# Retention output projection moved to the seven-product block scheme, with its operands, gate reloads and buffer lifetimes rearranged

A Trainium2 kernel in Tile, reviewed for correctness before it was run.

## The reference

~~~python
import math
import jax, jax.numpy as jnp
from jax import lax
import numpy as np
D_MODEL = 1024
BATCH = 1
SEQ = 128
DEPTH = 1
DEC_BATCH = 1
DEC_SEQ = 512
PAST_LEN = 256
GRID_W = 64
CHUNK = 128
N_RET_HEADS = 4
RET_DK = D_MODEL // 8
RET_DV = D_MODEL // 4
RET_QK = N_RET_HEADS * RET_DK
RET_V = N_RET_HEADS * RET_DV
N_SG_GROUPS = 4
SG_WIDTH = D_MODEL
SG_GROUP = SG_WIDTH // N_SG_GROUPS
D_FF = ((8 * D_MODEL // 3 + 127) // 128) * 128
N_MOD = 9
ROPE_THETA = 10000.0
EPS = 1e-6
IN_SIZES = (RET_QK, RET_QK, RET_V, RET_V, SG_WIDTH, SG_WIDTH, 2 * D_MODEL)
IN_WIDTH = sum(IN_SIZES)
IN_SPLITS = tuple(int(s) for s in np.cumsum(IN_SIZES)[:-1])
kernel_name = "hybrid_retention_gmlp_diffusion_step"
def _rms(x, g):
    xf = x.astype(jnp.float32)
    y = xf * lax.rsqrt(jnp.mean(xf * xf, axis=-1, keepdims=True) + EPS)
    return (y * g.astype(jnp.float32)).astype(x.dtype)
def _swiglu(h, w1, w2):
    a, b = jnp.split(h @ w1, 2, axis=-1)
    return (jax.nn.silu(a) * b) @ w2
def _axial_rope(L):
    rows = L // GRID_W
    r = jnp.repeat(jnp.arange(rows), GRID_W).astype(jnp.float32)
    col = (jnp.arange(rows * GRID_W) % GRID_W).astype(jnp.float32)
    nf = RET_DK // 4
    freqs = ROPE_THETA ** (-jnp.arange(nf, dtype=jnp.float32) / nf)
    ang = jnp.concatenate([r[:, None] * freqs, col[:, None] * freqs], axis=-1)
    return jnp.cos(ang), jnp.sin(ang)
def _apply_rope(x, cos, sin):
    half = RET_DK // 2
    x1, x2 = x[..., :half], x[..., half:]
    return jnp.concatenate([x1 * cos - x2 * sin, x1 * sin + x2 * cos], axis=-1)
def _retention_chunkwise(q, k, v, log_g, S0):
    B, H, L, _ = q.shape
    n = L // CHUNK
    idx = jnp.arange(CHUNK, dtype=jnp.float32)
    diff = idx[:, None] - idx[None, :]
    causal = diff >= 0
    dmask = jnp.where(causal, jnp.exp(log_g[:, None, None] * jnp.where(causal, diff, 0.0)), 0.0)
    q_dec = jnp.exp(log_g[:, None] * (idx + 1.0))[..., None]
    k_dec = jnp.exp(log_g[:, None] * (CHUNK - 1.0 - idx))[..., None]
    chunk_dec = jnp.exp(log_g * CHUNK)[:, None, None]
    def to_chunks(t):
        return t.reshape(B, H, n, CHUNK, t.shape[-1]).transpose(2, 0, 1, 3, 4)
    def step(S, qkv):
        qc, kc, vc = qkv
        scores = jnp.einsum('bhid,bhjd->bhij', qc, kc) * dmask
        o = (jnp.einsum('bhij,bhje->bhie', scores, vc)
             + jnp.einsum('bhid,bhde->bhie', qc * q_dec, S))
        S = S * chunk_dec + jnp.einsum('bhjd,bhje->bhde', kc * k_dec, vc)
        return S, o
    S, o = lax.scan(step, S0, (to_chunks(q), to_chunks(k), to_chunks(v)))
    o = o.transpose(1, 2, 0, 3, 4).reshape(B, H, L, v.shape[-1])
    return o, S
def _mixer(h, rope, S0f, S0b, w_in, decay_logit, g_ret, w_ret_br, g_sg, b_sg, w_sp, b_sp, w_sg_br, w_out):
    B, L, _ = h.shape
    z = h @ w_in
    q, k, v, g, u, vs, gates = jnp.split(z, IN_SPLITS, axis=-1)
    def heads(t, d):
        return t.reshape(B, L, N_RET_HEADS, d).transpose(0, 2, 1, 3).astype(jnp.float32)
    qh = heads(q, RET_DK) * (RET_DK ** -0.5)
    kh = heads(k, RET_DK)
    vh = heads(v, RET_DV)
    if rope is not None:
        qh = _apply_rope(qh, *rope)
        kh = _apply_rope(kh, *rope)
    log_g = jax.nn.log_sigmoid(decay_logit.astype(jnp.float32))
    of, Sf = _retention_chunkwise(qh, kh, vh, log_g[0], S0f.astype(jnp.float32))
    flip = lambda t: jnp.flip(t, axis=2)
    ob, Sb = _retention_chunkwise(flip(qh), flip(kh), flip(vh), log_g[1], S0b.astype(jnp.float32))
    r = of + flip(ob)
    mu = jnp.mean(r, axis=-1, keepdims=True)
    rc = r - mu
    r = rc * lax.rsqrt(jnp.mean(rc * rc, axis=-1, keepdims=True) + EPS)
    r = r.transpose(0, 2, 1, 3).reshape(B, L, RET_V) * g_ret.astype(jnp.float32)
    ret_out = (jax.nn.silu(g.astype(jnp.float32)) * r).astype(h.dtype) @ w_ret_br
    u = jax.nn.gelu(u)
    vsf = jax.nn.gelu(vs).astype(jnp.float32)
    vm = jnp.mean(vsf, axis=-1, keepdims=True)
    vc_ = vsf - vm
    vsn = vc_ * lax.rsqrt(jnp.mean(vc_ * vc_, axis=-1, keepdims=True) + EPS)
    vsn = (vsn * g_sg.astype(jnp.float32) + b_sg.astype(jnp.float32)).astype(h.dtype)
    n = L // CHUNK
    vsn = vsn.reshape(B, n, CHUNK, N_SG_GROUPS, SG_GROUP)
    sp = jnp.einsum('gij,bnjgc->bnigc', w_sp, vsn) + b_sp.T[:, :, None]
    sg_out = (u * sp.reshape(B, L, SG_WIDTH)) @ w_sg_br
    gate_r, gate_s = jnp.split(jax.nn.sigmoid(gates), 2, axis=-1)
    y = (gate_r * ret_out + gate_s * sg_out) @ w_out
    return y, Sf, Sb
def _layer(x, mod, rope, S0f, S0b, g_norm, w_ffn1_in, w_ffn1_out, w_in, decay_logit, g_ret, w_ret_br,
           g_sg, b_sg, w_sp, b_sp, w_sg_br, w_out, w_ffn2_in, w_ffn2_out):
    mo = lambda i: mod[:, i][:, None, :]
    hh = _rms(x, g_norm[0]) * (1 + mo(1)) + mo(0)
    x = x + 0.5 * mo(2) * _rms(_swiglu(hh, w_ffn1_in, w_ffn1_out), g_norm[1])
    hh = _rms(x, g_norm[2]) * (1 + mo(4)) + mo(3)
    y, Sf, Sb = _mixer(hh, rope, S0f, S0b, w_in, decay_logit, g_ret, w_ret_br, g_sg, b_sg, w_sp, b_sp, w_sg_br, w_out)
    x = x + mo(5) * _rms(y, g_norm[3])
    hh = _rms(x, g_norm[4]) * (1 + mo(7)) + mo(6)
    x = x + 0.5 * mo(8) * _rms(_swiglu(hh, w_ffn2_in, w_ffn2_out), g_norm[5])
    return x, Sf, Sb
def setup_inputs(seed: int = 0) -> dict:
    key = jax.random.key(seed)
    ks = jax.random.split(key, 24)
    nrm = lambda k, s, sc=1.0: jax.random.normal(k, s, jnp.float32) * sc
    D = D_MODEL
    base_logit = jnp.log(2.0 ** (5.0 + jnp.arange(N_RET_HEADS, dtype=jnp.float32)) - 1.0)
    return {
        "x_prompt": nrm(ks[0], (BATCH, SEQ, D)),
        "x_sample": nrm(ks[1], (DEC_BATCH, DEC_SEQ, D)),
        "state_ret_fwd": nrm(ks[2], (DEC_BATCH, DEPTH, N_RET_HEADS, RET_DK, RET_DV), 0.3),
        "state_ret_bwd": nrm(ks[3], (DEC_BATCH, DEPTH, N_RET_HEADS, RET_DK, RET_DV), 0.3),
        "c": nrm(ks[4], (DEC_BATCH, D)),
        "c_ctx": nrm(ks[5], (D,)),
        "w_ada": nrm(ks[6], (DEPTH, D, N_MOD * D), 0.3 * D ** -0.5),
        "b_ada": nrm(ks[7], (DEPTH, N_MOD * D), 0.1),
        "g_norm": 1.0 + nrm(ks[8], (DEPTH, 6, D), 0.1),
        "w_ffn1_in": nrm(ks[9], (DEPTH, D, 2 * D_FF), D ** -0.5),
        "w_ffn1_out": nrm(ks[10], (DEPTH, D_FF, D), D_FF ** -0.5),
        "w_in": nrm(ks[11], (DEPTH, D, IN_WIDTH), D ** -0.5),
        "ret_decay_logit": base_logit[None, None, :] + nrm(ks[12], (DEPTH, 2, N_RET_HEADS), 0.1),
        "g_ret": 1.0 + nrm(ks[13], (DEPTH, RET_V), 0.1),
        "w_ret_br": nrm(ks[14], (DEPTH, RET_V, D), RET_V ** -0.5),
        "g_sg": 1.0 + nrm(ks[15], (DEPTH, SG_WIDTH), 0.1),
        "b_sg": nrm(ks[16], (DEPTH, SG_WIDTH), 0.02),
        "w_sp": nrm(ks[17], (DEPTH, N_SG_GROUPS, CHUNK, CHUNK), CHUNK ** -0.5),
        "b_sp": 1.0 + nrm(ks[18], (DEPTH, N_SG_GROUPS, CHUNK), 0.1),
        "w_sg_br": nrm(ks[19], (DEPTH, SG_WIDTH, D), SG_WIDTH ** -0.5),
        "w_out": nrm(ks[20], (DEPTH, D, D), D ** -0.5),
        "w_ffn2_in": nrm(ks[21], (DEPTH, D, 2 * D_FF), D ** -0.5),
        "w_ffn2_out": nrm(ks[22], (DEPTH, D_FF, D), D_FF ** -0.5),
    }
def reference(x_prompt, x_sample, state_ret_fwd, state_ret_bwd, c, c_ctx, w_ada, b_ada, g_norm,
              w_ffn1_in, w_ffn1_out, w_in, ret_decay_logit, g_ret, w_ret_br, g_sg, b_sg, w_sp, b_sp,
              w_sg_br, w_out, w_ffn2_in, w_ffn2_out):
    yp = x_prompt
    ys = x_sample
    Bp = x_prompt.shape[0]
    Bs = x_sample.shape[0]
    rope = _axial_rope(x_sample.shape[1])
    zero_state = jnp.zeros((Bp, N_RET_HEADS, RET_DK, RET_DV), jnp.float32)
    new_f, new_b = [], []
    for l in range(DEPTH):
        lw = (g_norm[l], w_ffn1_in[l], w_ffn1_out[l], w_in[l], ret_decay_logit[l], g_ret[l], w_ret_br[l],
              g_sg[l], b_sg[l], w_sp[l], b_sp[l], w_sg_br[l], w_out[l], w_ffn2_in[l], w_ffn2_out[l])
        mod_ctx = (jax.nn.silu(c_ctx)[None, :] @ w_ada[l] + b_ada[l]).reshape(1, N_MOD, D_MODEL)
        mod_lat = (jax.nn.silu(c) @ w_ada[l] + b_ada[l]).reshape(Bs, N_MOD, D_MODEL)
        yp, Sf, Sb = _layer(yp, mod_ctx, None, zero_state, zero_state, *lw)
        new_f.append(Sf)
        new_b.append(Sb)
        ys, _, _ = _layer(ys, mod_lat, rope, state_ret_fwd[:, l], state_ret_bwd[:, l], *lw)
    new_state_ret_fwd = jnp.stack(new_f, axis=1).astype(x_prompt.dtype)
    new_state_ret_bwd = jnp.stack(new_b, axis=1).astype(x_prompt.dtype)
    return (yp, ys, new_state_ret_fwd, new_state_ret_bwd)
_first_inputs = setup_inputs
def setup_inputs(seed=0):
    import zlib
    import numpy as np
    out = dict(_first_inputs(seed))
    spreads = {}
    factors = {'state_ret_fwd': 64.0,
     'state_ret_bwd': 64.0,
     'g_ret': 23.926,
     'g_sg': 23.026,
     'b_sg': 64.0,
     'b_sp': 24.67}
    for name, (base, spread) in spreads.items():
        noise = np.random.default_rng([zlib.crc32(name.encode()), seed]).standard_normal(out[name].shape)
        drawn = base * np.exp(spread * noise) if base else spread * noise
        out[name] = __import__('jax').numpy.asarray(drawn.astype(out[name].dtype))
    for name, factor in factors.items():
        out[name] = (out[name] * factor).astype(out[name].dtype)
    return out
_narrow_inputs = setup_inputs
def setup_inputs(seed=0):
    out = dict(_narrow_inputs(seed))
    wider = {'g_ret': 5.5, 'g_sg': 5.5, 'b_sg': 10.04, 'b_sp': 5.5}
    for name, times in wider.items():
        mean = out[name].mean()
        out[name] = (mean + times * (out[name] - mean)).astype(out[name].dtype)
    return out
_drawn_inputs = setup_inputs
def setup_inputs(seed=0):
    import zlib
    import numpy as np
    out = dict(_drawn_inputs(seed))
    spreads = {}
    factors = {}
    for name, (base, spread) in spreads.items():
        noise = np.random.default_rng([zlib.crc32(name.encode()), seed]).standard_normal(out[name].shape)
        drawn = base * np.exp(spread * noise) if base else spread * noise
        out[name] = __import__('jax').numpy.asarray(drawn.astype(out[name].dtype))
    for name, factor in factors.items():
        out[name] = (out[name] * factor).astype(out[name].dtype)
    return out
~~~

## The kernel before

This version passed the check below.

Parts that the change does not touch are left out, as marked.

~~~python
from collections import deque
from contextlib import ExitStack
import numpy as np
import concourse.bass as bass
import concourse.tile as tile
from concourse import mybir
from concourse._compat import with_exitstack
F32 = mybir.dt.float32
F32R = mybir.dt.float32r
I32 = mybir.dt.int32
BF16 = mybir.dt.bfloat16
AF = mybir.ActivationFunctionType
ALU = mybir.AluOpType
PSUM = bass.MemoryType.PSUM
P = 128
KT = 8
T = 640
HT = T // 2
NA = 384
LAT = 512
DFF = 2816
NF = DFF // P
PARTS1 = ((0, 5), (5, 10), (10, 16), (16, 22))
PARTS2 = ((0, 4), (4, 8), (8, 12), (12, 15), (15, 18), (18, 22))
NH = 4
NCK = 5
EPS = 1e-6
NAHEAD = 5
RING = 5
RAW = 3
PEP = (0, 1, 2, 4, 7)
COLS = {"A": (0, NA), "B": (NA, T)}
GROUPS = {"A": ((0, NA, 0),), "B": ((NA, LAT, 0), (LAT, T, 1))}
@with_exitstack
def hybrid_kernel(ctx, tc, xT, wada, smalls, win1, wout1, wgrp, wmix, win2, wout2,
# ... lines 36 to 39 left out
    const = ctx.enter_context(tc.tile_pool(name="const", bufs=1))
    ring = ctx.enter_context(tc.tile_pool(name="ring", bufs=1))
    stat = ctx.enter_context(tc.tile_pool(name="stat", bufs=1))
    nrm = ctx.enter_context(tc.tile_pool(name="nrm", bufs=1))
    pm = ctx.enter_context(tc.tile_pool(name="pm", bufs=5, space=PSUM))
    px = ctx.enter_context(tc.tile_pool(name="px", bufs=3, space=PSUM))
    dram = ctx.enter_context(tc.tile_pool(name="dram", bufs=1, space=bass.MemoryType.DRAM))
    V, A, G, PE, SP = nc.vector, nc.scalar, nc.gpsimd, nc.tensor, nc.sync
    def r32(ap):
        return ap.bitcast(F32)
    src, steps, last = [], [], []
    def plain(ap, w, j, where=None):
        steps.append(("plain", len(src), w, j, where))
        last.append(len(steps) - 1)
        src.append((ap, w))
    def seven(apa, apb):
        for n in range(7):
            steps.append(("seven", len(src), n))
        last.extend([len(steps) - 1] * 2)
        src.extend([(apa, KT * P), (apb, KT * P)])
    def ffn_order(win, wout, parts, defer, split):
        for p, (f0, f1) in enumerate(parts):
            for f in range(f0, f1):
                if f >= split:
                    seven(win[2 * f], win[2 * f + 1])
                    continue
                for ab in range(2):
                    plain(win[2 * f + ab], KT * P, P)
            for m in range(KT):
                where = None if defer else "half"
                if p == len(parts) - 1:
                    if defer:
                        where = None if m < 3 else "wx" if m >= 6 else m - 3
                plain(wout[m, :, f0 * P:f1 * P], (f1 - f0) * P, P, where)
    ffn_order(win1, wout1, PARTS1, True, NF)
    for g in range(6):
        for u in range(4):
            plain(wgrp[g, u], KT * P, 512)
    for i in (36, 37, 38, 39):
        plain(wmix[i], KT * P, P)
    for j in range(0, 16, 2):
        i = 24 + j if j < 8 else j - 8
        seven(wmix[i], wmix[i + 1])
    for i in range(0, KT, 2):
        seven(wmix[9 + 2 * i], wmix[11 + 2 * i])
    for i in range(0, KT - 4, 2):
        seven(wmix[32 + i], wmix[33 + i])
    for i in [8 + 2 * m for m in range(KT)] + list(range(40, 56)):
        where = None
        if i >= 48 + RING:
            where = "wx" if i == 48 + RING else i - 51
        if i == 50:
            stop2 = len(steps)
        plain(wmix[i], KT * P, P, where)
    ahead2 = len(steps) + NAHEAD
    ffn_order(win2, wout2, PARTS2, False, PARTS2[0][1])
    steps[ahead2] = steps[ahead2][:4] + ("wx",)
    more_raw = next(s[1] for s in steps if s[0] == "seven")
    raws, parts_, wts = {}, {}, {}
    state = {"dma": 0, "prep": 0, "hi": 0, "add": 0, "use": 0, "hfree": False, "cap": NAHEAD, "half": None, "stop": stop2}
    def load(upto):
        while state["dma"] < min(upto, state["cap"], len(src)):
            i = state["dma"]
            if i >= NAHEAD and last[i - RAW - (i >= more_raw + RAW)] >= state["prep"]:
                return
            ap, w = src[i]
            if i == more_raw + RAW and "sv" not in state:
                return
            if RAW <= i < NAHEAD:
                raw = F1_tiles[5 - NAHEAD + i]
            elif i >= more_raw and (i - more_raw) % (RAW + 1) == RAW:
                raw = state["sv"].tile([P, KT * P], F32, tag="raw", name=f"raw{i}", bufs=1)
            else:
                raw = ring.tile([P, KT * P], F32, tag="raw", name=f"raw{i}", bufs=RAW)
            SP.dma_start(raw[:, :w], ap)
            raws[i] = raw
            state["dma"] += 1
    owners = []
    def ring_free(i):
        if steps[i][0] == "plain" and steps[i][4] not in (None, "half"):
            return state["hfree"] or steps[i][4] == "wx"
        if state["half"] is not None and (steps[i][0] == "seven" or steps[i][4] == "half"):
            return True
        return len(owners) < RING or not any(x in wts for x in owners[-RING])
    def ring_pair(name):
        owners.append([])
        return [ring.tile([P, KT * P], F32R, tag="w" + x, name=f"w{x}{name}", bufs=RING) for x in ("hi", "lo")]
    def half_slot(i, w):
# ... lines 128 to 130 left out
        else:
            pair, o, state["half"] = state["half"], 512, None
        owners[-1].append(i)
        return [x[:, o:o + w].rearrange("p (k j) -> p k j", j=P) for x in pair]
    S7 = {"add": (None, "V", "V", None, "V", None, "V"), "lo": ("V",) * 7}
    def do_add(i):
        kind, r, *more = steps[i]
        if kind == "plain":
            w, j, _ = more
            parts_[i] = raws.pop(r)[:, :w].rearrange("p (k j) -> p k j", j=j)
# ... lines 141 to 143 left out
        a11, a12, a21, a22 = wa[:, :512], wa[:, 512:], wb[:, :512], wb[:, 512:]
        def add(dst, x, y):
            ENG[S7["add"][n]].tensor_tensor(dst, x, y, op=ALU.add)
            return dst
        if n == 0:
            s = a11
        elif n == 1:
            s = state["s1"] = add(state["sv"].tile([P, 512], F32, tag="s1", name=f"s1_{i}", bufs=1), a21, a22)
        elif n == 2:
            s = state["s2"] = add(state["sv"].tile([P, 512], F32, tag="s2", name=f"s2_{i}", bufs=1), state["s1"], a11)
# ... lines 154 to 163 left out
    def do_hi(i):
        kind, _, *more = steps[i]
        if kind == "seven":
            hi, lo = half_slot(i, 512)
        else:
            w, j, where = more
            view = lambda t: t[:, :w].rearrange("p (k j) -> p k j", j=j)
            if where == "half":
                hi, lo = half_slot(i, w)
            elif where is None:
                state["half"] = None
                hi, lo = map(view, ring_pair(i))
                owners[-1].append(i)
            elif where == "wx":
                hi = view(state["wx"].tile([P, KT * P], F32R, tag="wxh", name=f"whi{i}", bufs=state["nwx"]))
                lo = view(state["wx"].tile([P, KT * P], F32R, tag="wxl", name=f"wlo{i}", bufs=state["nwx"]))
            else:
                hi, lo = (t[:, :w // P, where * P:(where + 1) * P] for t in (HH, HL))
        A.copy(hi, parts_[i])
        wts[i] = (hi, lo)
    def do_lo(i, eng=None):
        kind, *_, n = steps[i]
        hi, lo = wts[i]
        eng = ENG[S7["lo"][n]] if kind == "seven" else V
        eng.tensor_tensor(lo, parts_.pop(i), r32(hi), op=ALU.subtract)
    def ready(i):
        kind, r, *_ = steps[i]
        load(len(src))
        return r in raws and (kind == "plain" or r + 1 in raws and "sv" in state)
    def stream(upto, eng=None):
        while state["prep"] < min(upto, len(steps)):
            load(len(src))
            i = state["prep"]
            if i == state["hi"] and steps[i][0] == "plain" and isinstance(steps[i][4], int) and not state["hfree"]:
                return
            if i == state["add"]:
# ... lines 200 to 206 left out
    def flow(i, ahead=7):
        n = state["stop"]
        stream(i + 1)
        load(len(src))
        while state["add"] < min(i + ahead + 3, n) and ready(state["add"]):
            a = steps[state["add"]]
            if a[0] == "seven" and a[2] == 6 and state["prep"] <= state["add"] - 3:
                break
            do_add(state["add"])
            state["add"] += 1
        while state["hi"] < min(i + ahead + 2, state["add"]) and ring_free(state["hi"]):
            do_hi(state["hi"])
            state["hi"] += 1
        while state["prep"] < min(i + ahead + 1, state["hi"]):
            do_lo(state["prep"])
            state["prep"] += 1
    def take(ahead=2, eng=None):
# ... lines 224 to 226 left out
        return wts.pop(i)
    def take7(i=None):
        if i is None:
            i = state["use"]
# ... lines 231 to 233 left out
    cst = const.tile([P, P + 4], F32, name="cst")
    ident, dv = cst[:, 0:P], cst[:, P:P + 4]
    ones = const.tile([P, P], F32, name="ones")
    V.memset(ones, 1.0)
    mods = const.tile([P, 2, 72], F32, name="mods")
    small = const.tile([P, 168], F32, name="small")
# ... lines 240 to 243 left out
    sv = const.tile([P, 2, 6, KT], F32, name="sv")
    vst = const.tile([P, NCK, 2, 6], F32, name="vst")
    vmv = const.tile([P, NCK, 2], F32, name="vmv")
    vrs = const.tile([P, NCK], F32, name="vrs")
    vnm = const.tile([P, NCK], F32, name="vnm")
    F0 = stat.tile([P, KT, T], F32, name="F0")
    f1_cm = tc.tile_pool(name="pf1", bufs=1)
    F1 = f1_cm.__enter__().tile([P, KT, T], F32, name="F1")
    dec_cm = tc.tile_pool(name="dec", bufs=1)
    dec = dec_cm.__enter__()
    Dm = dec.tile([P, NH, P], F32, name="Dm")
    Gfb = dec.tile([P, NH, 2, P], F32, name="Gfb")
    kdv = dec.tile([P, NH, 2], F32, name="kdv")
    gC = dec.tile([P, 2 * NH], F32, name="gC")
    F1_tiles = [F1.rearrange("p k t -> p (k t)")[:, i * 1024:(i + 1) * 1024] for i in range(5)]
    HH = stat.tile([P, KT, T], F32R, name="HH")
    HL = stat.tile([P, KT, T], F32R, name="HL")
    xscr = dram.tile([P, KT, T], F32, name="xscr")
    gscr = dram.tile([2, KT, P, T], F32, name="gscr")
    def newton_rsqrt(pool, dst, src, scale, tag):
        n = dst.shape[-1]
        s = (3.0 / 8.0) ** 0.5
        v = pool.tile([P, 8], F32, tag="nv", name=f"nv{tag}", bufs=2)[:, :n]
        y = pool.tile([P, 8], F32, tag="ny", name=f"ny{tag}", bufs=2)[:, :n]
        t = pool.tile([P, 8], F32, tag="nt", name=f"nt{tag}", bufs=2)[:, :n]
        V.tensor_scalar(v, src, -s * scale, -s * EPS, op0=ALU.mult, op1=ALU.add)
        V.tensor_scalar(y.bitcast(I32), v.bitcast(I32), -0.5, 519955797.0, op0=ALU.mult, op1=ALU.add)
        V.tensor_tensor(t, y, y, op=ALU.mult)
# ... lines 272 to 275 left out
        V.scalar_tensor_tensor(t, t, 1.25 / s, t, op0=ALU.add, op1=ALU.mult)
        V.scalar_tensor_tensor(dst, t, 1.875, y, op0=ALU.add, op1=ALU.mult)
    def mm3(ps, w, h, ks, c0, c1, kk0=0, start=None, stop=None):
        whi, wlo = w
        hh, hl = h
        for n, k in enumerate(ks):
            wc = kk0 + n
            first = (n == 0) if start is None else (start and n == 0)
# ... lines 284 to 293 left out
    class Norm:
        def __init__(self, pool, part, tag):
# ... lines 296 to 298 left out
            self.acc = pool.tile([P, self.n], F32, tag="acc" + part, name=f"acc{tag}", bufs=1)
            self.terms = [self.acc]
            self.k = 0
            self.R = None
        def square(self, src, sq=None):
            if self.k == 0:
                sq = self.acc
# ... lines 306 to 310 left out
        def add(self, sq, eng):
            if eng is PE:
                self.terms.append(sq)
            elif eng == "at once":
                if self.R is None:
                    self.R = px.tile([P, 512], F32, tag="px", name=f"cs{self.tag}")
# ... lines 317 to 326 left out
        def colsum(self, cs=None):
# ... lines 328 to 332 left out
            if cs is None:
                cs = px.tile([P, 512], F32, tag="px", name=f"cs{self.tag}")
# ... lines 335 to 339 left out
        def rsqrt(self):
            nb = self.n // P
            self.rs = self.pool.tile([P, 4], F32, tag="rs", name=f"rs{self.tag}", bufs=2)[:, :nb]
# ... lines 343 to 346 left out
    def ntmp(pool, n, name):
        return pool.tile([P, NA], F32, tag="ntmp", name=name, bufs=5)[:, :n]
# ... lines 349 to 373 left out
    def ada_load(upto):
        while adas["dma"] < min(upto, 72):
# ... lines 376 to 378 left out
            else:
                wa = pa.tile([P, 1024], F32, tag="wa", name=f"wa{d}", bufs=WA)
# ... lines 381 to 383 left out
    def ada_lat(t):
        jk = pa.tile([P, 1024], BF16, tag="junk", name=f"junk{t}", bufs=1)
        V.tensor_tensor_reduce(out=jk, in0=adas[t], in1=cb[:, 0, :], scale=1.0, scalar=0.0,
                               op0=ALU.mult, op1=ALU.add, accum_out=mods[:, 0, ADA[t]:ADA[t] + 1])
    def ada_ctx(t):
        jk = pa.tile([P, 1024], BF16, tag="junk", name=f"junkc{t}", bufs=1)
# ... lines 390 to 402 left out
    ADA = [c * 8 + k for k in range(8) for c in (1, 0)] + list(range(16, 72))
    NORM_OF = {1: 0, 2: 1, 4: 2, 5: 3, 7: 4, 8: 5}
# ... lines 405 to 419 left out
    class Boundary:
        def __init__(self, X, Y, SRC, kt, accumulate, si, sn, mn, tag, spill=None, out=None, pre=()):
            self.X, self.Y, self.SRC, self.kt, self.accumulate = X, Y, SRC, kt, accumulate
            self.si, self.sn, self.mn, self.tag, self.spill, self.out, self.pre = si, sn, mn, tag, spill, out, pre
# ... lines 424 to 519 left out
    ENG = {"V": V, "G": G, "A": A, "P": PE, "T": "at once", "s": True}
    H = (HH, HL)
    nb = T - NA
    def psum(name):
        return pm.tile([P, 512], F32, tag="pm", name=name)
    def ffn(opener, Y, tag, lead, bgs, parts, defer=False):
# ... lines 526 to 532 left out
        def blockB(f, j, w, later=False, free=False):
            psB = (px if free else pm).tile([P, 512], F32, tag="px" if free else "pm", name=f"pB{tag}{f}")
            def one():
                mm3(psB[:, 0:nb], w[0], H, range(KT), NA, T)
            def two():
# ... lines 538 to 587 left out
    def right_forms(pool, h, TH, TL, tag):
# ... lines 589 to 592 left out
        def make(k):
            t = {}
            def block(name, kk, c, eng):
                def go():
                    t[name] = pool.tile([P, HT], F32, tag="b" + name, name=f"b{name}{tag}{k}", bufs=2 if name in ("11", "21") else 1)
                    eng.tensor_tensor(t[name], r32(hh[:, kk, c * HT:(c + 1) * HT]), r32(hl[:, kk, c * HT:(c + 1) * HT]), op=ALU.add)
                return go
            def form(n, f, to, x, y, eng):
                def go():
                    a, b = t[x], t[y]
                    if f:
# ... lines 604 to 619 left out
        return [at(0, 0), right[0], right[1], at(q, 0), right[2], right[3], at(q, 1)], todo
    def pair7(name, forms, out):
        X, Yb, Z = {}, {}, {}
        t = {}
# ... lines 624 to 663 left out
    def ffn7(HID, Y, tag, lead, open_forms, tasks, parts):
        hh, hl = HID
        ws, pss, finish = lead
        NE = len(ws)
# ... lines 668 to 716 left out
        for j in range(f1 - f0):
# ... lines 718 to 726 left out
            psB = (px if j == 0 else pm).tile([P, 512], F32, tag="px" if j == 0 else "pm", name=f"pB{tag}{j}")
# ... lines 728 to 740 left out
        class Gated:
            def __init__(self, j):
                self.j = j
            def c11(self, s):
# ... lines 745 to 775 left out
    WA = 2
    NWA = 12
# ... lines 778 to 812 left out
    def decays(pool, dst):
        e = pool.tile([P, 8], F32, name="lg_e")
        z = pool.tile([P, 8], F32, name="lg_z")
        z2 = pool.tile([P, 8], F32, name="lg_z2")
        acc = pool.tile([P, 8], F32, name="lg_acc")
        lg = pool.tile([P, 8], F32, name="lg")
# ... lines 819 to 849 left out
        QS = float(P) ** -0.5
# ... lines 851 to 854 left out
    with ExitStack() as es:
        ada_cm = tc.tile_pool(name="ada", bufs=1, side="right")
        pa = ada_cm.__enter__()
        st_cm = tc.tile_pool(name="start", bufs=1)
        st = st_cm.__enter__()
        cb = pa.tile([P, 2, 1024], F32, name="cb")
        dst = pa.tile([P, 4, P], F32, name="dst")
        sums = st.tile([P, 1024], F32, name="sums")
        st_tiles = [st.tile([P, 1024], F32, name=f"st{i}") for i in range(NWA - WA - 2)]
# ... lines 864 to 869 left out
        pes = [px.tile([P, 512], F32, tag="px", name=f"adaps{i}") for i in range(2)]
# ... lines 871 to 904 left out
        def o_m(k):
# ... lines 906 to 911 left out
            V.scalar_tensor_tensor(sv[:, :, 0, k], m[:, 1], 1.0, gn[:, 0, k:k + 1].to_broadcast([P, 2]), op0=ALU.add, op1=ALU.mult)
        def o_h(k, act=True):
            hfs[k] = h_pre(nrm, "A", nxA.R, F0, k, 0, 0, "f0", act)
        def o_b(k, act=False):
# ... lines 916 to 929 left out
        OPS = {
# ... lines 931 to 966 left out
        def open_hidden():
            st_cm.__exit__(None, None, None)
            p = es.enter_context(tc.tile_pool(name="ffn1", bufs=1, reuse_waits="tile"))
            return p, (p.tile([P, 6, T], F32R, name="hidh1"), p.tile([P, 6, T], F32R, name="hidl1"))
# ... lines 971 to 973 left out
        state["wx"] = es.enter_context(tc.tile_pool(name="wx1", bufs=1, side="right", reuse_waits="tile"))
# ... lines 975 to 996 left out
    mix_cm = tc.tile_pool(name="mix1", bufs=1, reuse_waits="tile")
    ph = mix_cm.__enter__()
    rp = ph.tile([P, 2, 4, 64], F32, name="rp")
    SP.dma_start(rp, rope)
    def head_evac(h):
        vs = {}
        def go(c, ps):
            if not vs:
                vs["qk"] = ph.tile([P, NCK, 256], F32, tag="qk", name=f"qk{h}", bufs=1)
            A.copy(vs["qk"][:, c, :], ps[:, :256])
            vh, vl = vs[c] = [ph.tile([P, 256], F32R, tag="v" + x, name=f"v{x}{h}{c}", bufs=8) for x in "hl"]
# ... lines 1008 to 1018 left out
    def head_tasks(h, v):
        t = {}
        qkv = v["qk"]
        def s_rope():
            st = t["st"] = ph.tile([P, 2, 256], F32, tag="st0", name=f"st0_{h}", bufs=1)
# ... lines 1024 to 1035 left out
            t["qkT"] = ph.tile([P, NCK, 2, P], F32, tag="qkT", name=f"qkT{h}", bufs=1)
        def s_kd():
            hi, lo = t["kd"] = [ph.tile([P, NCK, 2, P], F32R, tag=f"kd{i}", name=f"kd{h}{i}", bufs=1) for i in range(2)]
# ... lines 1039 to 1042 left out
        def s_tr(cs):
            def go():
                ps = px.tile([P, 512], F32, tag="px", name=f"tr{h}{cs[0]}")
# ... lines 1046 to 1050 left out
        def s_qs():
            qs = t["qs"] = ph.tile([P, 2, 4, P], F32, tag="qs", name=f"qs{h}", bufs=1)
# ... lines 1053 to 1055 left out
        def s_sc(cs):
            def go():
                if "sT" not in t:
                    t["sT"] = [ph.tile([P, NCK, P], F32R, tag=f"sT{i}", name=f"sT{h}{i}", bufs=1) for i in range(2)]
                ps = px.tile([P, 512], F32, tag="px", name=f"sc{h}{cs[0]}")
# ... lines 1061 to 1070 left out
        def s_st(pairs):
            def go():
                if "S" not in t:
                    t["S"] = ph.tile([P, 2, 3, 256], F32, tag="S", name=f"S{h}", bufs=1)
                S = t["S"]
                ps = px.tile([P, 512], F32, tag="px", name=f"ds{h}{pairs[0]}")
# ... lines 1077 to 1090 left out
        def s_pv(cs):
            def go():
                if "rn" not in t:
                    t["rn"] = r32(ph.tile([P, NCK, 256], F32R, tag="kd0", name=f"rn{h}", bufs=1))
                ps = px.tile([P, 512], F32, tag="px", name=f"pv{h}{cs[0]}")
# ... lines 1096 to 1104 left out
                st6 = ph.tile([P, 2, 6], F32, tag="st6", name=f"st6{h}{cs[0]}", bufs=2)
                mv = ph.tile([P, 2, 2], F32, tag="mv", name=f"mv{h}{cs[0]}", bufs=2)
# ... lines 1107 to 1109 left out
                rs = ph.tile([P, 2], F32, tag="rs2", name=f"rs{h}{cs[0]}", bufs=2)
                newton_rsqrt(ph, rs[:, :n], mv[:, :n, 1], 1.0, f"pv{h}{cs[0]}")
                for i, c in enumerate(cs):
                    V.tensor_scalar(t["rn"][:, c, :], ps[:, i * 256:(i + 1) * 256], mv[:, i, 0:1], rs[:, i:i + 1],
                                    op0=ALU.subtract, op1=ALU.mult)
            return go
        def s_rt(cs):
            def go():
                n = len(cs)
                ps = px.tile([P, 512], F32, tag="px", name=f"rt{h}{cs[0]}")
                for a in range(2):
                    for i, c in enumerate(cs):
                        o = (a * n + i) * P
                        PE.transpose(ps[:, o:o + P], t["rn"][:, c, a * P:(a + 1) * P], ident)
                A.copy(F0[:, 2 * h:2 * h + 2, cs[0] * P:(cs[-1] + 1) * P], ps[:, :2 * n * P].rearrange("p (a t) -> p a t", a=2))
            return go
        def pause():
            pass
# ... lines 1128 to 1132 left out
    def group(g, evac):
# ... lines 1134 to 1137 left out
        for u in range(4):
            w = w0 if u == 0 and w0 else take7() if g == 5 else take(eng=V)
            for c in range(done if u == 0 else 0, NCK):
                for k in (2 * u, 2 * u + 1):
# ... lines 1142 to 1146 left out
    for h in range(NH):
        vs, move = head_evac(h)
        if h == 0:
            b1.lead["E"] = lambda c: move(c, pg0[c])
            b1.run(B1B)
        else:
            group(h, move)
        bg.extend(head_tasks(h, vs))
    VS = F1.rearrange("p k t -> p (k t)").rearrange("p (c f) -> p c f", c=NCK)
    def vs_evac(j):
        def go(c, ps):
            o = VS[:, c, j * 512:(j + 1) * 512]
            A.activation(o, ps, AF.Gelu_apprx_tanh)
            V.bn_stats(vst[:, c, j, :], o)
        return go
    def purge():
        for i in [i for i in wts if i < state["use"]]:
            del wts[i]
    tail = {}
    def close_heads():
        mix_cm.__exit__(None, None, None)
        dec_cm.__exit__(None, None, None)
        pool = ctx.enter_context(tc.tile_pool(name="tail", bufs=1, side="right", reuse_waits="tile"))
        state["sv"] = ctx.enter_context(tc.tile_pool(name="sv", bufs=1, side="right", reuse_waits="tile"))
        tail["R"] = [pool.tile([P, KT * T], F32R, name=x) for x in ("R2", "R3")]
        tail["cm"] = tc.tile_pool(name="ft1", bufs=1, side="right", reuse_waits="tile")
        tail["forms"], todo = right_forms(tail["cm"].__enter__(), H, *tail["R"], "h")
        bg.extend(todo)
        rate["n"] = 2
    group(4, vs_evac(0))
    purge()
    state["hfree"] = False
    bg.append(close_heads)
    group(5, vs_evac(1))
    def one(w, src, name, mid=None):
        psA = pm.tile([P, 512], F32, tag="pm", name=name + "A")
        mm3(psA[:, :NA], w, src, range(KT), 0, NA)
        if mid:
            mid()
        psB = pm.tile([P, 512], F32, tag="pm", name=name + "B")
        mm3(psB[:, :nb], w, src, range(KT), NA, T)
        return psA[:, :NA], psB[:, :nb]
    def ln_stats():
# ... lines 1190 to 1193 left out
    def ln_step(f, c):
        def go():
            o = VS[:, c, f * 512:(f + 1) * 512]
            A.activation(o, o, AF.Identity, bias=vnm[:, c:c + 1], scale=vrs[:, c:c + 1])
        return go
    ln_stats()
    forms_left = list(bg)
    bg.clear()
    for n, x in enumerate([ln_step(f, c) for f in range(2) for c in range(NCK)]):
        bg.extend([*forms_left[2 * n:2 * n + 2], x])
    bg.extend(forms_left[20:])
    stores = deque()
    for m in range(KT - 4, KT):
        g1 = one(take7(), H, f"gr{m}", lambda: bgrun(4))
        for i, part in enumerate("AB"):
            c0, c1 = COLS[part]
            s = ntmp(nrm, c1 - c0, f"tg{m}{part}")
            A.activation(s, g1[i], AF.Sigmoid)
            stores.append((gscr[1, m, :, c0:c1], s))
            if len(stores) > 2:
                SP.dma_start(*stores.popleft())
        bgrun(4)
    bgrun(len(bg))
    bg.extend(lambda x=x: SP.dma_start(*x) for x in stores)
    tail["cm"].__exit__(None, None, None)
    forms, (R2, R3) = tail["forms"], tail["R"]
    Z = tuple(x.rearrange("p (k t) -> p k t", k=KT) for x in (R2, R3))
    held = []
    def sevens(items):
        for name, out in items:
            q = pair7(name, forms, out)
            q[0]()
            bgrun()
            for f in held:
                f()
                bgrun()
            for f in q[1:5]:
                f()
                bgrun()
            held[:] = q[5:]
    halves = (slice(0, HT), slice(HT, T))
    class Gate:
        def __init__(self, m, func):
            self.m, self.func = m, func
        def dst(self, n, h, s):
            if s is None:
                s = ntmp(nrm, HT, f"c21{self.func}{self.m}")
            return s
        def block(self, n, h, s, src, scale):
            d = self.dst(n, h, s)
            A.activation(d, src, self.func, scale=scale)
            self.then(self.m + n, halves[h], d)
        def c11(self, s):
            self.block(0, 0, s, s, 1.0)
        def c21(self, ps):
            self.block(1, 0, None, ps, -1.0)
        def c22(self, s):
            self.block(1, 1, s, s, -1.0)
        def c12(self, s):
            self.block(0, 1, s, s, 1.0)
    class Ret(Gate):
        def then(self, m, h, d):
            V.scalar_tensor_tensor(F0[:, m, h], F0[:, m, h], gret_s[:, m:m + 1], d, op0=ALU.mult, op1=ALU.mult)
    class Stored(Gate):
        def __init__(self, m, i):
            super().__init__(m, AF.Sigmoid)
            self.i = i
        def then(self, m, h, d):
            bg.append(lambda: SP.dma_start(gscr[self.i, m, :, h], d))
    with tc.tile_pool(name="mix2", bufs=1, side="right", reuse_waits="tile") as ph:
        wsp_s = ph.tile([P, 4, P], F32, name="wsp_s")
        bsp_s = ph.tile([P, 4, P], F32, name="bsp_s")
        rw = ph.tile([P, 4, P], F32, name="rw")
        SP.dma_start(wsp_s, wsp)
        SP.dma_start(bsp_s, bsp.partition_broadcast(P))
        def row_sums():
            ps = px.tile([P, 512], F32, tag="px", name="rowsum")
            PE.matmul(ps, lhsT=ones, rhs=wsp_s.rearrange("p g i -> p (g i)"), start=True, stop=True)
            A.copy(rw.rearrange("p g i -> p (g i)"), ps)
        class Gelu(Gate):
            def __init__(self, m):
                super().__init__(m, AF.Gelu_apprx_tanh)
                self.gu = {}
            def dst(self, n, h, s):
                if n not in self.gu:
                    self.gu[n] = ph.tile([P, T], F32, tag="gu", name=f"gu{self.m + n}", bufs=2)
                return self.gu[n][:, halves[h]]
            def then(self, m, h, d):
                pass
            def c12(self, s):
                super().c12(s)
                bg.extend(lambda n=n: sp_step(self.m + n, self.gu[n]) for n in range(2))
        def sp_step(m, s):
            g = m // 2
            bias = ph.tile([P, P], F32, tag="spb", name=f"spb{m}", bufs=2)
            V.scalar_tensor_tensor(bias, rw[:, g, :], bsg_s[:, m:m + 1], bsp_s[:, g, :], op0=ALU.mult, op1=ALU.add)
            for part, cs in (("A", (0, 1, 2)), ("B", (3, 4))):
                c0, c1 = COLS[part]
                n = len(cs)
                ps = px.tile([P, 512], F32, tag="px", name=f"sp{m}{part}")
                for i, c in enumerate(cs):
                    PE.matmul(ps[:, i * P:(i + 1) * P], lhsT=VS[:, c, m * P:(m + 1) * P], rhs=wsp_s[:, g, :], start=True, stop=True)
                t = ph.tile([P, NA], F32, tag="spt", name=f"spt{m}{part}", bufs=1)[:, :c1 - c0].rearrange("p (c d) -> p c d", c=n)
                V.scalar_tensor_tensor(t, ps[:, :n * P].rearrange("p (c d) -> p c d", c=n), gsg_s[:, m:m + 1],
                                       bias.unsqueeze(1).to_broadcast([P, n, P]), op0=ALU.mult, op1=ALU.add)
                V.tensor_tensor(VS[:, cs[0]:cs[0] + n, m * P:(m + 1) * P], s[:, c0:c1].rearrange("p (c d) -> p c d", c=n), t, op=ALU.mult)
        bg.append(row_sums)
        sevens([(f"g{m}", Ret(m, AF.Silu)) for m in range(0, KT, 2)])
        sevens([(f"u{m}", Gelu(m)) for m in range(0, KT, 2)])
        sevens([(f"gs{m}", Stored(m, 0)) for m in range(0, KT, 2)])
    with tc.tile_pool(name="mix3", bufs=1, side="right", reuse_waits="tile") as ph:
        sevens([("gr0", Stored(0, 1))])
        gates = {}
        def tmp640(name):
            return ph.tile([P, T], F32, tag="t640", name=name, bufs=5)
        def reload(i, m):
            if m < KT:
                gates[i, m] = tmp640(f"gt{i}{m}")
                SP.dma_start(gates[i, m], gscr[i, m])
        def chunks(x):
            return x.rearrange("p (c d) -> p c d", c=NCK)
        def split(dst, m, s, eng=V):
            hi, lo = (chunks(x[:, m, :]) for x in dst)
            A.copy(hi, s)
            eng.tensor_tensor(lo, s, r32(hi), op=ALU.subtract)
        last7 = pair7("gr2", forms, Stored(2, 1))
        reload(0, 0)
        reload(0, 1)
        last7[0]()
        for f in held:
            f()
            bgrun()
        for n in range(1, 7):
            last7[n]()
            bgrun()
            for m in {1: (0, 1), 2: (2, 3), 4: (4, 5), 5: (6, 7)}.get(n, ()):
                split(Z, m, VS[:, :, m * P:(m + 1) * P], V)
        bgrun(len(bg))
        for m in range(KT):
            s1 = one(take7(), Z, f"sg{m}")
            for i, part in enumerate("AB"):
                c0, c1 = COLS[part]
                V.tensor_tensor(F1[:, m, c0:c1], gates[0, m][:, c0:c1], s1[i], op=ALU.mult)
            split(H, m, chunks(F0[:, m, :]))
            reload(0, m + 2)
        reload(1, 0)
        reload(1, 1)
        for m in range(KT):
            r1 = one(take7(), H, f"rt{m}")
            s = tmp640(f"tr{m}")
            for i, part in enumerate("AB"):
                c0, c1 = COLS[part]
                V.tensor_tensor(s[:, c0:c1], gates[1, m][:, c0:c1], r1[i], op=ALU.mult)
            V.tensor_tensor(s, s, F1[:, m, :], op=ALU.add)
            split(Z, m, chunks(s))
            reload(1, m + 2)
        state["hfree"] = True
    with ExitStack() as es:
        wx_cm = tc.tile_pool(name="wx2", bufs=1, side="right", reuse_waits="tile")
        state["wx"], state["nwx"] = wx_cm.__enter__(), 1
        SP.dma_start(F1[:, :, 0:NA], xscr[:, :, 0:NA])
        SP.dma_start(F1[:, :, NA:T], xscr[:, :, NA:T])
        b2 = Boundary(F1, F0, Z, KT, False, 3, 4, 6, "n3", spill=xscr)
        first, ps2 = state["use"], []
        state["use"] += NAHEAD + 1
        def o_k2(k, *us):
            for i in us:
                if len(ps2) == i:
                    ps2.append(psum(f"pAf2_{i}") if i < NAHEAD else px.tile([P, 512], F32, tag="px", name=f"pAf2_{i}"))
                mm3(ps2[i][:, :NA], wts[first + i], H, [k], 0, NA, kk0=k, start=k == 0, stop=k == KT - 1)
        b2.lead = {"k": o_k2}
        b2.run(B2A)
        HID = tuple(R2[:, i * 4 * T:(i + 1) * 4 * T].rearrange("p (k t) -> p k t", k=4) for i in range(2))
        state["stop"] = len(steps)
        tasks = deque()
        def finish2(evac):
            b2.lead["E"] = evac
            b2.run(B2B)
            b2.run("oA oB")
            f1_cm.__exit__(None, None, None)
        def open_forms():
            wx_cm.__exit__(None, None, None)
            cm = tc.tile_pool(name="forms", bufs=1, reuse_waits="tile")
            fm = cm.__enter__()
            forms, todo = right_forms(fm, H, fm.tile([P, KT * T], F32R, name="TH2"), R3, "f")
            tasks.extend(todo)
            return forms, lambda: cm.__exit__(None, None, None)
        kt = ffn7(HID, F0, "f2", ([wts[first + i] for i in range(NAHEAD + 1)], ps2, finish2), open_forms, tasks, PARTS2)
        fx = es.enter_context(tc.tile_pool(name="pf1b", bufs=1, reuse_waits="tile"))
        X2 = fx.tile([P, KT, T], F32, name="X2")
        b3 = Boundary(X2, F0, HID, kt, True, 5, None, None, "n5", spill=xscr, out=yT)
        b3.run(B3)
def _layout(inp):
# ... lines 1387 to 1393 left out
    d["xT"] = x.T.reshape(KT, P, T).transpose(1, 0, 2)
    direct = np.isin(np.arange(72), [c * 8 + k for k in PEP for c in (0, 1)])[:, None, None]
    d["wada"] = np.where(direct, mtile(inp["w_ada"][0]), inp["w_ada"][0].T.reshape(72, P, 1024))
    d["smalls"] = np.concatenate([
        inp["g_norm"][0].reshape(48, P).T, feat(inp["b_ada"][0]), feat(inp["g_ret"][0]),
# ... lines 1399 to 1409 left out
    d["wgrp"] = np.stack([g.reshape(4, 2, P, 512).transpose(0, 2, 1, 3).reshape(4, P, 1024) for g in grp])
    u, gt = mtile(w[:, 3072:4096]), mtile(w[:, 2048:3072])
    gr, gs = mtile(w[:, 5120:6144]), mtile(w[:, 6144:7168])
    sg, rb, wo = (mtile(inp[n][0]) for n in ("w_sg_br", "w_ret_br", "w_out"))
    d["wmix"] = np.concatenate([u, np.stack([sg, gs], axis=1).reshape(16, P, 1024), gt, gr, rb, wo])
    d["s0f"], d["s0b"] = inp["state_ret_fwd"][0, 0], inp["state_ret_bwd"][0, 0]
    d["wsp"] = inp["w_sp"][0].transpose(2, 0, 1)
# ... lines 1417 to 1430 left out
_INS = ["xT", "wada", "smalls", "win1", "wout1", "wgrp", "wmix", "win2", "wout2",
        "s0f", "s0b", "wsp", "bsp", "rope", "consts"]
_OUTS = [(P, KT, T), (NH, P, 256), (NH, P, 256)]
def kernel(**inputs):
# ... lines 1435 to 1439 left out
    for name in _INS:
        a = host[name]
        arrays[f"in_{name}_dram"] = a
        args.append(nc.dram_tensor(f"in_{name}_dram", a.shape, mybir.dt.from_np(a.dtype), kind="ExternalInput").ap())
    for i, shape in enumerate(_OUTS):
        args.append(nc.dram_tensor(f"out_{i}_dram", shape, F32, kind="ExternalOutput").ap())
# ... lines 1446 to 1453 left out
~~~

## The change

The projection by `w_ret_br` is moved from plain three-term matmuls to the seven-product scheme that the gate and FFN matmuls already use, which saves one block product in eight. The right-hand sums are formed in place in `F0` during the eight `sg` matmuls, and their high and low parts go into unused corners of `HH`/`HL`, two small `own` tiles and a `low` tile that takes `F1`'s space. The gated `sg` result moves from `F1` into rows of `F0` that have been used up. Gates now stream through three small slots, and a new `F1` is opened before the boundary.

~~~diff
--- before.py
+++ after.py
@@ -83,9 +83,13 @@
     for i in range(0, KT, 2):
         seven(wmix[9 + 2 * i], wmix[11 + 2 * i])
     for i in range(0, KT - 4, 2):
         seven(wmix[32 + i], wmix[33 + i])
-    for i in [8 + 2 * m for m in range(KT)] + list(range(40, 56)):
+    for m in range(KT):
+        plain(wmix[8 + 2 * m], KT * P, P)
+    for i in range(40, 48, 2):
+        seven(wmix[i], wmix[i + 1])
+    for i in range(48, 56):
         where = None
         if i >= 48 + RING:
             where = "wx" if i == 48 + RING else i - 51
         if i == 50:
@@ -1302,24 +1306,25 @@
         sevens([(f"u{m}", Gelu(m)) for m in range(0, KT, 2)])
         sevens([(f"gs{m}", Stored(m, 0)) for m in range(0, KT, 2)])
     with tc.tile_pool(name="mix3", bufs=1, side="right", reuse_waits="tile") as ph:
         sevens([("gr0", Stored(0, 1))])
-        gates = {}
-        def tmp640(name):
-            return ph.tile([P, T], F32, tag="t640", name=name, bufs=5)
-        def reload(i, m):
-            if m < KT:
-                gates[i, m] = tmp640(f"gt{i}{m}")
-                SP.dma_start(gates[i, m], gscr[i, m])
+        todo = deque([(0, m, slice(*COLS[part])) for m in range(KT) for part in "AB"]
+                     + [(1, m + n, halves[h]) for m in range(0, KT, 2) for n, h in ((0, 0), (1, 1), (1, 0), (0, 1))])
+        here = deque()
+        def reload():
+            if todo:
+                i, m, c = todo.popleft()
+                here.append(ph.tile([P, NA], F32, tag="tg", name=f"gt{i}{m}_{c.start}", bufs=3)[:, :c.stop - c.start])
+                SP.dma_start(here[-1], gscr[i, m, :, c])
         def chunks(x):
             return x.rearrange("p (c d) -> p c d", c=NCK)
         def split(dst, m, s, eng=V):
             hi, lo = (chunks(x[:, m, :]) for x in dst)
             A.copy(hi, s)
             eng.tensor_tensor(lo, s, r32(hi), op=ALU.subtract)
         last7 = pair7("gr2", forms, Stored(2, 1))
-        reload(0, 0)
-        reload(0, 1)
+        for _ in range(3):
+            reload()
         last7[0]()
         for f in held:
             f()
             bgrun()
@@ -1328,26 +1333,92 @@
             bgrun()
             for m in {1: (0, 1), 2: (2, 3), 4: (4, 5), 5: (6, 7)}.get(n, ()):
                 split(Z, m, VS[:, :, m * P:(m + 1) * P], V)
         bgrun(len(bg))
+        q = KT // 2
+        f1_cm.__exit__(None, None, None)
+        low_cm = tc.tile_pool(name="low", bufs=1, reuse_waits="tile")
+        low = low_cm.__enter__().tile([P, KT, T], F32R, name="TL3")
+        corner = {"11": (0, 0), "12": (0, 1), "21": (1, 0), "22": (1, 1)}
+        blk = lambda x, k, b: x[:, q * corner[b][0] + k, halves[corner[b][1]]]
+        own = [ph.tile([P, q, HT], F32R, name=f"th{n}") for n in range(2)]
+        place = ("12", "11", "22", "21")
+        high = [lambda k: blk(HH, k, "12"), lambda k: blk(HL, k, "12"), lambda k: own[0][:, k, :], lambda k: own[1][:, k, :]]
+        def direct(k, b):
+            def go():
+                A.copy(blk(HH, k, b), blk(F0, k, b))
+                V.tensor_tensor(blk(HL, k, b), blk(F0, k, b), r32(blk(HH, k, b)), op=ALU.subtract)
+            return go
+        def summed(k, n, x, y, neg):
+            def go():
+                t = blk(F0, k, place[n])
+                if neg:
+                    V.scalar_tensor_tensor(t, blk(F0, k, x), -1.0, blk(F0, k, y), op0=ALU.mult, op1=ALU.subtract)
+                else:
+                    V.tensor_tensor(t, blk(F0, k, x), blk(F0, k, y), op=ALU.subtract)
+                A.copy(high[n](k), t)
+            return go
+        def rest(k, n):
+            return lambda: V.tensor_tensor(blk(low, k, place[n]), blk(F0, k, place[n]), r32(high[n](k)), op=ALU.subtract)
+        home = lambda m: m // 2 + q * (m % 2)
+        make = deque()
+        for k in range(q):
+            make.extend([direct(k, "22"), direct(k, "11"), direct(k, "21"), summed(k, 2, "22", "12", False),
+                         summed(k, 0, "11", "12", False), summed(k, 1, "22", "11", True), rest(k, 2), summed(k, 3, "11", "21", True),
+                         rest(k, 0), rest(k, 1), rest(k, 3)])
         for m in range(KT):
             s1 = one(take7(), Z, f"sg{m}")
+            for _ in range(7):
+                if make:
+                    make.popleft()()
             for i, part in enumerate("AB"):
                 c0, c1 = COLS[part]
-                V.tensor_tensor(F1[:, m, c0:c1], gates[0, m][:, c0:c1], s1[i], op=ALU.mult)
-            split(H, m, chunks(F0[:, m, :]))
-            reload(0, m + 2)
-        reload(1, 0)
-        reload(1, 1)
-        for m in range(KT):
-            r1 = one(take7(), H, f"rt{m}")
-            s = tmp640(f"tr{m}")
-            for i, part in enumerate("AB"):
-                c0, c1 = COLS[part]
-                V.tensor_tensor(s[:, c0:c1], gates[1, m][:, c0:c1], r1[i], op=ALU.mult)
-            V.tensor_tensor(s, s, F1[:, m, :], op=ALU.add)
-            split(Z, m, chunks(s))
-            reload(1, m + 2)
+                V.tensor_tensor(F0[:, home(m), c0:c1], here.popleft(), s1[i], op=ALU.mult)
+                reload()
+        class Joined(Gate):
+            def __init__(self, m):
+                self.m = m
+            def block(self, n, h, s, src, scale):
+                s = self.dst(n, h, s)
+                g = here.popleft()
+                if scale < 0:
+                    V.scalar_tensor_tensor(s, src, -1.0, g, op0=ALU.mult, op1=ALU.mult)
+                else:
+                    V.tensor_tensor(s, src, g, op=ALU.mult)
+                reload()
+                m, c = self.m + n, halves[h]
+                V.tensor_tensor(s, s, F0[:, home(m), c], op=ALU.add)
+                highs.append((m, c, s))
+            func = "rt"
+        highs, lows = deque(), deque()
+        def settle(n):
+            while lows:
+                m, c, s = lows.popleft()
+                V.tensor_tensor(Z[1][:, m, c], s, r32(Z[0][:, m, c]), op=ALU.subtract)
+            for _ in range(min(n, len(highs))):
+                lows.append(highs.popleft())
+                m, c, s = lows[-1]
+                A.copy(Z[0][:, m, c], s)
+        sums = [(lambda k, n=n: (high[n](k), blk(low, k, place[n]))) for n in range(4)]
+        at = lambda b: lambda k: (blk(HH, k, b), blk(HL, k, b))
+        forms = [at("11"), sums[0], sums[1], at("21"), sums[2], sums[3], at("22")]
+        held = []
+        for m in range(0, KT, 2):
+            q7 = pair7(f"rt{m}", forms, Joined(m))
+            for f in (q7[0], *held, *q7[1:5]):
+                n = len(highs)
+                f()
+                settle(n)
+            held = q7[5:]
+        for f in held:
+            n = len(highs)
+            f()
+            settle(n)
+        settle(9)
+        settle(9)
+        low_cm.__exit__(None, None, None)
+        f1_cm = tc.tile_pool(name="pf1a", bufs=1, reuse_waits="tile")
+        F1 = f1_cm.__enter__().tile([P, KT, T], F32, name="F1a")
         state["hfree"] = True
     with ExitStack() as es:
         wx_cm = tc.tile_pool(name="wx2", bufs=1, side="right", reuse_waits="tile")
         state["wx"], state["nwx"] = wx_cm.__enter__(), 1
~~~

## The check

The check is the build for the chip, then a run in the instruction-level simulator with its race detector on. The run must end, and the outputs must be finite and agree with the reference within bounds. The ways it can end:

A. it passes
B. a data race: two accesses to the same memory (SBUF, PSUM or DRAM) that nothing orders, a PSUM bank conflict among them
C. a semaphore race: a wait that different increments can meet, or an increment or clear that is not ordered with a wait and can change what the wait sees
D. deadlock or hang: instructions wait on each other for ever, whether the build finds the cycle, the simulator stops, or the run times out
E. NaN or inf turns up in an output or on the way
F. wrong values: finite, but they differ from the reference by more than the check allows
G. a read of memory that was never written or still holds another tile's data, or an access out of bounds
H. the build refuses the kernel: no space, an operand or instruction that the hardware rules do not allow, or a check of the builder such as low-precision accumulation
I. the chip stops the program with an error

## The review, before the run

**Signs and forms: safe.** The weight side uses only adds, so C21 and C22 come out negated, and `Joined` multiplies by -1 where `scale < 0`. With T3 = B22-B12, the four `summed` calls give 22-12, 11-12, -(22-12)-11 and T2-21. These are T3, -T1, -T2 and T4, which match the weight forms a11, s1, s2, a12, s3, a22, s4. Inside one `k` the order is right: all three `direct` calls come before any in-place overwrite.

**Least trusted place: `F0` as source, scratch and destination.** Each `k` puts 11 entries in `make`: three `direct`, `summed` 2, 0, 1, `rest` 2, `summed` 3, then `rest` 0, 1, 3. Each trip pops seven (`for _ in range(7)`). The trip then writes all columns of one row: `V.tensor_tensor(F0[:, home(m), c0:c1], here.popleft(), s1[i], op=ALU.mult)`.

- m=0: entries 1–7 run, ending at `rest(0, 2)`. `home(0)` is 0, so row 0 is overwritten with gate × sg. Still pending for k=0 on row 0 are `summed(0, 3, "11", "21", True)`, which reads row 0 columns 0:320 as -T2, `rest(0, 0)` on row 0 columns 320:640, and `rest(0, 1)` on row 0 columns 0:320.
- m=1: those entries run and read the sg product. T4 for k=0 becomes -(gate·sg) - B21. The low parts of the first two sums become (gate·sg) - high, so high plus low is the sg product instead of -T1 and -T2.
- m=2: 21 entries are done. Row 1 needs entries through `rest(1, 1)`, the 21st, so it is just safe.
- m=3: row 5 needs 22 entries and has 28.
- m=4 to m=7: rows 2, 6, 3 and 7 need 32, 33, 43 and 44 entries and have 35, 42, 44 and 44. All are safe.

Only the first trip is short: row 0 needs ten entries and gets seven. No other line drains `make`. Tile keeps program order for these accesses, so this is an ordered overwrite, not a race. Every value is finite and written.

The damage is large. One of the four k tiles in three products (s1·-T1, s2·-T2, a22·T4) uses unrelated data, so C12, C21 and C22 are wrong for every output pair. C11 uses only P1 and P2 and survives. The terms do not cancel, and the error is comparable to the branch itself. It passes through `w_out` and the norm into yp and ys.

**Other checks**
- `HH`/`HL`: the `gr2` products read them before the first `direct`, and `hfree` is set only after the last `rt` product.
- `VS`: it is fully split into `Z` before `f1_cm.__exit__`. `finish2` looks up `f1_cm` late and so closes the new pool.
- `Z`: `settle` writes it only after all `sg` matmuls, and the two final `settle(9)` calls drain both queues.
- Gates: 16 + 16 loads meet 16 + 16 uses, three ahead, and each slot is read before its `reload`. The order (0,0), (1,1), (1,0), (0,1) matches when C11, C22, C21 and C12 become complete.
- Weights: the source count is unchanged. 28 half slots is an even number, so no half stays open. `stop2` still falls before `wmix[50]`.
- PSUM: the only two-input PSUM uses pair one PSUM operand with SBUF.
- Temporaries: `s` from `ntmp` lives up to two steps longer over five slots, a small deadlock risk.
- Space: mix3 needs 3×1536 + 2×5120 = 14848 bytes per partition, against 12800 before and 13824 in mix2. `low` equals `F1` in size. A refusal for 1 KiB is possible.

Chances: A 3%, B 1%, C 0.5%, D 4%, E 0.5%, F 83%, G 1%, H 6.5%, I 0.5%.

Forecast: F.

## The result

The version gave wrong values.

~~~text
output 0 (1, 128, 1024): relative error 1.091e-01 (under 2e-2 is asked for); farthest at (0, 110, 588): -1.2653411626815796 for 0.07117512822151184
output 1 (1, 512, 1024): relative error 8.312e-02 (under 2e-2 is asked for); farthest at (0, 492, 185): 1.6083364486694336 for 0.14820659160614014
output 2 (1, 1, 4, 128, 256): relative error 1.982e-06 (under 2e-2 is asked for); farthest at (0, 0, 1, 20, 21): -16.562061309814453 for -16.562162399291992
output 3 (1, 1, 4, 128, 256): relative error 2.090e-06 (under 2e-2 is asked for); farthest at (0, 0, 2, 88, 123): 38.03884506225586 for 38.03895950317383
~~~

## The repair

A later version passed the same check. Against the failing version:

~~~diff
--- before.py
+++ after.py
@@ -1361,20 +1361,20 @@
             return lambda: V.tensor_tensor(blk(low, k, place[n]), blk(F0, k, place[n]), r32(high[n](k)), op=ALU.subtract)
         home = lambda m: m // 2 + q * (m % 2)
         make = deque()
         for k in range(q):
             make.extend([direct(k, "22"), direct(k, "11"), direct(k, "21"), summed(k, 2, "22", "12", False),
                          summed(k, 0, "11", "12", False), summed(k, 1, "22", "11", True), rest(k, 2), summed(k, 3, "11", "21", True),
                          rest(k, 0), rest(k, 1), rest(k, 3)])
         for m in range(KT):
             s1 = one(take7(), Z, f"sg{m}")
-            for _ in range(7):
-                if make:
+            if make and m % 2 == 0:
+                for _ in range(11):
                     make.popleft()()
             for i, part in enumerate("AB"):
                 c0, c1 = COLS[part]
                 V.tensor_tensor(F0[:, home(m), c0:c1], here.popleft(), s1[i], op=ALU.mult)
                 reload()
         class Joined(Gate):
             def __init__(self, m):
                 self.m = m
             def block(self, n, h, s, src, scale):
~~~

## Why

**The fault.** During the eight `sg` matmuls, `F0` serves as source of the right-hand sums, as scratch for them in place, and as destination of the gated result. Two lines set the pace. `for _ in range(7):` pops up to seven entries of `make` per trip, and `V.tensor_tensor(F0[:, home(m), c0:c1], here.popleft(), s1[i], op=ALU.mult)` then overwrites a whole row of `F0`.

Each `k` puts eleven entries in `make`. For k=0 the first seven are three `direct`, `summed` 2, 0 and 1, and `rest(0, 2)`. The other four are `summed(0, 3, "11", "21", True)`, `rest(0, 0)`, `rest(0, 1)` and `rest(0, 3)`. By `corner`, blocks "11" and "12" of k=0 are the two halves of row 0, and `home(0)` is 0.

1. Trip m=0 runs entries 1 to 7, then writes gate × sg over row 0.
2. Trip m=1 runs entries 8 to 11 of k=0, then three of k=1. Entry 8 should read -T2 in block "11" and finds the product, so T4 and both its parts are wrong. Entries 9 and 10 subtract correct high parts from the product, so the low parts of the first two sums are wrong and large.

Row k may be written once 11k+10 entries have run, and row 4+k once 11k+11 have.

| m | row | entries needed | entries run |
|---|---|---|---|
| 0 | 0 | 10 | 7 |
| 1 | 4 | 11 | 14 |
| 2 | 1 | 21 | 21 |
| 3 | 5 | 22 | 28 |
| 4 | 2 | 32 | 35 |
| 5 | 6 | 33 | 42 |
| 6 | 3 | 43 | 44 |
| 7 | 7 | 44 | 44 |

Only the first trip is short.

**The message.** Three of the seven products take one wrong k tile out of four. In the Winograd form that the sums follow, C11 does not use them; C21, C12 and C22 do (the body of `pair7` is not printed). By `Gate`, C12 and C22 cover tokens 320 to 639, so there every tile of the projection is wrong. In tokens 0 to 319 only the odd tiles (C21) are wrong.

With `LAT = 512`, the prompt sits in columns 512 to 639, wholly in the worse half. The report agrees: output 0 has the larger error (1.091e-01 against 8.312e-02), and the farthest points fall in columns 622 and 492. Outputs 2 and 3 are the retention states, formed by the heads before this code, and they are right to about 2e-06.

No race or unwritten read is reported, because the overwrite stands in program order, Tile keeps that order, and every value read is finite and written.

**The repair.** `if make and m % 2 == 0:` with `for _ in range(11):` runs all entries of one `k` on each even trip, before that trip's write. The counts after the trips are 11, 11, 22, 22, 33, 33, 44 and 44, which meet every need in the table. This is a cure, since every sum is finished before its row is reused. The test `if make` is always true on even trips and does nothing. The repair changes nothing else, and it passed, so signs, gate order, `settle`, the pools and the weight stream were not at fault. Eleven pops on every trip under the old guard would also meet the table (not run).

**Not settled.** No intermediate tile was compared, so how large the error is inside the branch, before `w_out` and the norm, is not shown.

## On a chip

The fault would give the same kind of wrong `yp` and `ys` on a chip, with no error raised, because the emitted program itself overwrites row 0 before entries 8 to 10 read it. This rests on the code; no chip run is shown.

## The review in hindsight

The review was right on the letter, the line and the trip. The step that decided it was writing out the eleven entries of `make`, mapping blocks to rows through `corner`, and setting the pops done against the pops needed for each `home(m)`: "row 0 needs ten entries and gets seven". Going through all eight trips mattered, since seven others hold and the average pace of seven per trip looks ample. It also separated an ordered overwrite from a race correctly.

One sentence goes beyond the evidence: "the error is comparable to the branch itself" was asserted without arithmetic, and the run only gives 8 to 11 percent at the outputs. The space and deadlock suspicions did not come true.

## What to carry to other kernels

When a buffer is turned from source into scratch and then into destination, list the last reader of each row and count, trip by trip, whether it has been issued before the row is overwritten. A queue drained at a fixed rate can be fast enough on average and still be short on the first trip. Automatic ordering keeps conflicting accesses to a tile in the order in which the code is written, so an overwrite written too early can give finite wrong values and no race report. Outputs that stay right, and the regions where errors are larger, help to locate the wrong block.
